# A change to a kernel

A Trainium2 kernel in raw Bass for eight cores. Each change is traced through the code before it is run; then its result is given, and at the end why.

## The inputs

From the reference program:

~~~python
D_MODEL = 1024
BATCH = 8
SEQ = 2048
DEPTH = 1
DEC_BATCH = 128
DEC_SEQ = 1
PAST_LEN = 16384
PAGE_SIZE = 128
LRU_WIDTH = 768
N_LRU_BLOCKS = 6
LRU_BLOCK = LRU_WIDTH // N_LRU_BLOCKS
LRU_CONV = 4
LRU_C = 8.0
SC_WIDTH = 768
SC_GROUPS = 6
SC_CONV = 3
N_MEM = 256
XA_HEADS = 4
XA_HEAD_DIM = 128
XA_WIDTH = XA_HEADS * XA_HEAD_DIM
N_BRANCH = 3
EPS = 1e-6
IN_COLS = 2 * LRU_WIDTH + 4 * SC_WIDTH + 2 * XA_WIDTH + N_BRANCH * D_MODEL
SPLIT_POINTS = (
    LRU_WIDTH,
    2 * LRU_WIDTH,
    2 * LRU_WIDTH + SC_WIDTH,
    2 * LRU_WIDTH + 2 * SC_WIDTH,
    2 * LRU_WIDTH + 3 * SC_WIDTH,
    2 * LRU_WIDTH + 4 * SC_WIDTH,
    2 * LRU_WIDTH + 4 * SC_WIDTH + XA_WIDTH,
    2 * LRU_WIDTH + 4 * SC_WIDTH + 2 * XA_WIDTH,
)
kernel_name = "hawk_shortconv_memxattn_step"
def setup_inputs(seed: int = 0) -> dict:
    key = jax.random.key(seed)
    ks = jax.random.split(key, 32)
    f32 = jnp.float32
    nrm = lambda k, shape, s: (jax.random.normal(k, shape, f32) * s)
    x_prompt = nrm(ks[0], (BATCH, SEQ, D_MODEL), 1.0)
    x_sample = nrm(ks[1], (DEC_BATCH, DEC_SEQ, D_MODEL), 1.0)
    cache_mem_k = nrm(ks[2], (DEPTH, DEC_BATCH, N_MEM, XA_HEADS, XA_HEAD_DIM), 1.0)
    cache_mem_v = nrm(ks[3], (DEPTH, DEC_BATCH, N_MEM, XA_HEADS, XA_HEAD_DIM), 1.0)
    state_lru_h = nrm(ks[4], (DEPTH, DEC_BATCH, LRU_WIDTH), 0.5)
    state_lru_conv = nrm(ks[5], (DEPTH, DEC_BATCH, LRU_CONV - 1, LRU_WIDTH), 1.0)
    state_sconv = nrm(ks[6], (DEPTH, DEC_BATCH, SC_CONV - 1, SC_WIDTH), 1.0)
    mem_prompt = nrm(ks[7], (BATCH, N_MEM, D_MODEL), 1.0)
    norm_g = 1.0 + nrm(ks[8], (DEPTH, D_MODEL), 0.02)
    mem_norm_g = 1.0 + nrm(ks[9], (DEPTH, D_MODEL), 0.02)
    w_in = nrm(ks[10], (DEPTH, D_MODEL, IN_COLS), D_MODEL ** -0.5)
    lru_conv_w = nrm(ks[11], (DEPTH, LRU_CONV, LRU_WIDTH), LRU_CONV ** -0.5)
    lru_conv_b = nrm(ks[12], (DEPTH, LRU_WIDTH), 0.01)
    lru_wa = nrm(ks[13], (DEPTH, N_LRU_BLOCKS, LRU_BLOCK, LRU_BLOCK), LRU_BLOCK ** -0.5)
    lru_ba = nrm(ks[14], (DEPTH, LRU_WIDTH), 0.01)
    lru_wx = nrm(ks[15], (DEPTH, N_LRU_BLOCKS, LRU_BLOCK, LRU_BLOCK), LRU_BLOCK ** -0.5)
    lru_bx = nrm(ks[16], (DEPTH, LRU_WIDTH), 0.01)
    a_c = jax.random.uniform(ks[17], (DEPTH, LRU_WIDTH), f32, 0.9, 0.999)
    a0 = a_c ** (1.0 / LRU_C)
    lru_lambda = jnp.log(a0) - jnp.log1p(-a0)
    lru_wo = nrm(ks[18], (DEPTH, LRU_WIDTH, D_MODEL), LRU_WIDTH ** -0.5)
    sconv_w = nrm(ks[19], (DEPTH, SC_CONV, SC_WIDTH), SC_CONV ** -0.5)
    sconv_wo = nrm(ks[20], (DEPTH, SC_WIDTH, D_MODEL), SC_WIDTH ** -0.5)
    xa_wk = nrm(ks[21], (DEPTH, D_MODEL, XA_WIDTH), D_MODEL ** -0.5)
    xa_wv = nrm(ks[22], (DEPTH, D_MODEL, XA_WIDTH), D_MODEL ** -0.5)
    xa_wo = nrm(ks[23], (DEPTH, XA_WIDTH, D_MODEL), XA_WIDTH ** -0.5)
    w_out = nrm(ks[24], (DEPTH, D_MODEL, D_MODEL), D_MODEL ** -0.5)
    final_norm_g = 1.0 + nrm(ks[25], (D_MODEL,), 0.02)
    return {
        "x_prompt": x_prompt, "x_sample": x_sample,
        "cache_mem_k": cache_mem_k, "cache_mem_v": cache_mem_v,
        "state_lru_h": state_lru_h, "state_lru_conv": state_lru_conv,
        "state_sconv": state_sconv, "mem_prompt": mem_prompt,
        "norm_g": norm_g, "mem_norm_g": mem_norm_g, "w_in": w_in,
        "lru_conv_w": lru_conv_w, "lru_conv_b": lru_conv_b,
        "lru_wa": lru_wa, "lru_ba": lru_ba, "lru_wx": lru_wx, "lru_bx": lru_bx,
        "lru_lambda": lru_lambda, "lru_wo": lru_wo,
        "sconv_w": sconv_w, "sconv_wo": sconv_wo,
        "xa_wk": xa_wk, "xa_wv": xa_wv, "xa_wo": xa_wo,
        "w_out": w_out, "final_norm_g": final_norm_g,
    }
~~~

## The kernel

This version passes the check below. Parts that the changes do not touch are left out, as marked.

~~~python
import itertools
import math
from contextlib import ExitStack
import numpy as np
import concourse.bass as bass
import concourse.mybir as mybir
from concourse.bass_utils import run_bass_kernel_spmd
F32 = mybir.dt.float32
BF16 = mybir.dt.bfloat16
AF = mybir.ActivationFunctionType
ALU = mybir.AluOpType
AX = mybir.AxisListType
NCORES = 8
T = 2048
TS = 16
TT = T + TS
D = 1024
KC = 8
W = 768
NCH = 6
NM = 256
XW = 512
IN_COLS = 8704
EPS = 1e-6
SCALE = 1.0 / math.sqrt(128.0)
C_LX, C_LG, C_SB, C_SCG, C_SH, C_SG, C_Q, C_QG, C_MG = 0, 768, 1536, 2304, 3072, 3840, 4608, 5120, 5632
JORD = (1, 5, 0, 2, 3, 4, 6, 7)
EXTRA = (("g", 0), ("g", 1), ("q", 2), ("g", 2), ("q", 3), ("g", 3))
def weight_plan():
    def blk(c):
        return ("in", c)
# ... lines 32 to 36 left out
    for n in range(NCH):
        plan.append((f"A{n}", [blk(C_LX + n * 128), blk(C_LG + n * 128)]))
        plan.append((f"G{n}", [blk(C_SG + n * 128), extra[n]]))
        plan.append((f"B{n}", [blk(C_SCG + n * 128), blk(C_SH + n * 128)]))
    for j in JORD:
        plan.append((f"Mg{j}", [blk(C_MG + x * 1024 + j * 128) for x in range(3)]))
        plan.append((f"Mo{j}", [("lwo", j), ("swo", j), ("xwo", j)]))
    plan.append(("xo0", [("xwo", j) for j in range(4)]))
    plan.append(("xo1", [("xwo", j) for j in range(4, 8)]))
    return plan
PIECE = {"in": (8, 128), "lwo": (6, 128), "swo": (6, 128), "xwo": (4, 128)}
WPLAN = weight_plan()
WL_N = sum(128 * PIECE[kind][0] * PIECE[kind][1] for _, ps in WPLAN for kind, _ in ps)
NSLOT = 4
SLOT_E = 3072
class Tok:
    __slots__ = ("name", "w", "r", "over")
    def __init__(self, name="", over=()):
        self.name = name
        self.w = None
        self.r = {}
        self.over = list(over)
class Stream:
    def __init__(self, key, sem):
        self.key = key
        self.sem = sem
        self.cnt = 0
        self.seen = {}
        self.ops = []
        self.pending = False
class Sched:
    def __init__(self, nc):
        self.nc = nc
        self.sems = {}
        self.streams = {}
        self.dma_cnt = {}
    def add_stream(self, key, sem):
        self.sems[key] = sem
        self.streams[key] = Stream(key, sem)
    def add_dma_sem(self, key, sem):
        self.sems[key] = sem
        self.dma_cnt[key] = 0
    def _needs(self, st, reads, writes):
        needs = {}
        def need(ev):
            if ev is None:
                return
            k, v = ev
            if needs.get(k, 0) < v:
                needs[k] = v
# ... lines 87 to 116 left out
        def run(eng, waits=waits, fn=fn, inc=inc):
            for k, v in waits:
                eng.wait_ge(sems[k], v)
            ins = fn(eng)
            if inc:
                ins.then_inc(sem, 1)
# ... lines 123 to 129 left out
    def dma(self, key, semkey, out, in_, reads=(), writes=(), nowait=False, after=(), **kw):
        st = self.streams[key]
        waits = [] if nowait else self._needs(st, list(reads) + list(after), writes)
        self.dma_cnt[semkey] += 16
        ev = (semkey, self.dma_cnt[semkey])
        sems = self.sems
        def run(eng, waits=waits):
            for k, v in waits:
                eng.wait_ge(sems[k], v)
            eng.dma_start(out=out, in_=in_, **kw).then_inc(sems[semkey], 16)
        st.ops.append(run)
        for t in writes:
            t.w = ev
            t.r = {}
        for t in reads:
            if t.r.get(semkey, 0) < ev[1]:
                t.r[semkey] = ev[1]
    def wait_dma(self, keys, semkey):
        v = self.dma_cnt[semkey]
        sems = self.sems
        for k in keys:
            st = self.streams[k]
            if v and st.seen.get(semkey, 0) < v:
                st.seen[semkey] = v
                st.ops.append(lambda eng, v=v: eng.wait_ge(sems[semkey], v))
# ... lines 155 to 172 left out
            def run(eng, waits=waits):
                for kk, v in waits:
                    eng.wait_ge(sems[kk], v)
# ... lines 176 to 180 left out
        def mk(key):
            def body(eng):
                for o in ss[key].ops:
                    o(eng)
            return body
# ... lines 186 to 190 left out
def build_program():
    nc = bass.Bass("TRN2", target_bir_lowering=False)
    def din(name, shape):
        return nc.dram_tensor(name, shape, F32, kind="ExternalInput").ap()
    def dout(name, shape):
        return nc.dram_tensor(name, shape, F32, kind="ExternalOutput").ap()
# ... lines 197 to 210 left out
    qsd = nc.dram_tensor("qsd", [TS, XW], BF16, kind="Internal").ap()
# ... lines 212 to 219 left out
    with es:
        def sb(name, shape, dt):
            return es.enter_context(nc.sbuf_tensor(name, shape, dt))
# ... lines 223 to 236 left out
        SIT = SIT_t[:].rearrange("p (n s b) -> p n s b", n=NCH, s=8)
# ... lines 238 to 240 left out
        SO = SO_t[:].rearrange("p (a b) -> p a b", a=NCH)
# ... lines 242 to 244 left out
        RW = 26120
        R = sb("R", [128, RW], F32)
        def carve(off_b, nelem, dt):
            assert off_b % 4 == 0
            if dt == F32:
                assert off_b // 4 + nelem <= RW, (off_b, nelem)
                return R[:, off_b // 4: off_b // 4 + nelem]
            assert nelem % 2 == 0 and off_b // 4 + nelem // 2 <= RW, (off_b, nelem)
            return R[:, off_b // 4: off_b // 4 + nelem // 2].bitcast(BF16)
        SLOT_B = SLOT_E * 2
        Z0 = NSLOT * SLOT_B
        O_WAB = Z0
        O_LXP = O_WAB + 3072
        O_XC = O_LXP + 8208
        O_SCG = O_XC + 8192
        O_CINP = O_SCG + 4096
        O_THR = O_CINP + 8208
        O_THI = O_THR + 8192
        O_A2 = O_THI + 8192
        O_KT = O_A2 + 8192
        O_VB = O_KT + 2048
        O_QT = O_VB + 2048
        O_PTE = O_QT + 8192
        O_RD = O_PTE + 4096
        O_QS = O_RD + 4096
        O_SQG = O_QS + 1024
        assert O_SQG + 2048 <= RW * 4
        PP = [es.enter_context(nc.psum_tensor(f"PP{i}", [128, 1024], F32)) for i in range(3)]
        PQ = es.enter_context(nc.psum_tensor("PQ", [128, 1024], F32))
        PS, PX = PQ[:, 0:512], PQ[:, 512:1024]
# ... lines 275 to 278 left out
        S = Sched(nc)
        for k in ["pe", "act", "dve", "pool", "sp"]:
            S.add_stream(k, es.enter_context(nc.semaphore("s_" + k)))
        NXB = 9
        NXR = 16
        dsem_names = (["cst", "wab", "wkv", "out", "wo", "fg", "prm", "kv0", "kv1"] + [f"x{i}" for i in range(NXB)] + [f"k{i}" for i in range(2)] + ["qb0", "qb1", "qsd"]
                      + [f"v{i}" for i in range(6)] + [f"ws{i}" for i in range(NSLOT)] + [f"fl{i}" for i in range(NXR)]
                      + [f"yo{i}" for i in range(5)] + [f"xq{i}" for i in range(1, NXB)])
        for k in dsem_names:
            S.add_dma_sem(k, es.enter_context(nc.semaphore("d_" + k)))
        block = es.enter_context(nc.Block())
        state = {"pp": 0}
        def next_pp():
            i = state["pp"] % 3
            state["pp"] += 1
            return PP[i], tPP[i]
        slots = [carve(i * SLOT_B, SLOT_E, BF16) for i in range(NSLOT)]
        tslot = [Tok(f"slot{i}") for i in range(NSLOT)]
        wtiles, WT = [], {}
        w_off = 0
        for name, ps in WPLAN:
# ... lines 300 to 304 left out
            assert e_off <= SLOT_E, e_off
            WT[name] = len(wtiles)
            wtiles.append((w_off, e_off, lst))
            w_off += 128 * e_off
        wstate = {"issued": 0, "cap": WT["B5"]}
        def w_issue_upto(i, after=()):
            while wstate["issued"] <= min(i, wstate["cap"], len(wtiles) - 1):
                j = wstate["issued"]
                sl = j % NSLOT
                off, width, _ = wtiles[j]
                src = wl[off:off + 128 * width].rearrange("(p e) -> p e", p=128)
                S.dma("pool", f"ws{sl}", slots[sl][:, 0:width], src, writes=[tslot[sl]], after=after)
                wstate["issued"] += 1
        def w_get(name):
            i = WT[name]
            assert wstate["issued"] > i, name
            sl = i % NSLOT
            views = []
            for (off, kc, ncols) in wtiles[i][2]:
                v = slots[sl][:, off:off + kc * ncols].rearrange("p (k c) -> p k c", k=kc)
                views.append([v[:, k, :] for k in range(kc)])
            return views, tslot[sl]
        def mm_group(out_ap, pairs, reads, wtok, last_inc=True):
            n = len(pairs)
            for i, (l, r) in enumerate(pairs):
                S.op("pe", lambda e, l=l, r=r, i=i: e.matmul(out_ap, l, r, start=(i == 0), stop=(i == n - 1)),
                     reads=reads, writes=[wtok], inc=(last_inc and i == n - 1))
        HALF = 1024
# ... lines 333 to 335 left out
        NT = len(tiles)
        t_uTi = [Tok(f"uT{i}") for i in range(17)]
        t_uTh = [Tok("uTh0"), Tok("uTh1")]
        def u_toks(lo, hi):
            if lo >= T:
                return [t_uTi[16]]
            return t_uTi[lo // 128: hi // 128]
        def unit(lhs, arr, lo, reads):
            pp, tk = next_pp()
            for b in range(2):
                pairs = [(lhs[k], arr[:, k, lo + b * 512: lo + (b + 1) * 512]) for k in range(len(lhs))]
                mm_group(pp[:, b * 512:(b + 1) * 512], pairs, reads, tk, last_inc=(b == 1))
            return pp, tk
        def uunit(lhs, h, wtk):
            return unit(lhs, uT, h * HALF, [wtk] + u_toks(h * HALF, (h + 1) * HALF))
        def samp_mm(out_ap, lhs, wtk, bank_tok, inc=True):
            mm_group(out_ap, [(lhs[k], uT[:, k, T:TT]) for k in range(KC)], [wtk, t_uTi[16]], bank_tok, last_inc=inc)
# ... lines 353 to 374 left out
        def x_load(ti, after=(), queue="sp"):
            src, nr, kind, c0 = tiles[ti]
            S.dma(queue, f"x{ti % NXB}" if queue == "sp" else f"xq{ti}", xbuf[ti % NXB][0:nr, :], src, writes=[t_x[ti % NXB]], after=after)
        def n_sq(ti):
            src, nr, kind, c0 = tiles[ti]
            xb_, tx = xbuf[ti % NXB], t_x[ti % NXB]
            S.op("act", lambda e, xb_=xb_, nr=nr, ti=ti: e.activation(out=junk[0:nr, :], in_=xb_[0:nr, :], func=AF.Square,
                                                                      accum_out=stat[0:nr, ti:ti + 1]),
                 reads=[tx, t_stat], writes=[t_st0[ti], t_junk])
            S.op("act", lambda e, nr=nr, ti=ti: e.activation(out=stat[0:nr, ti:ti + 1], in_=stat[0:nr, ti:ti + 1], func=AF.Sqrt,
                                                             scale=1.0 / D, bias=epst[0:nr, 0:1]),
                 reads=[t_st0[ti], t_eps], writes=[t_st0[ti]])
        def n_scale(ti):
            src, nr, kind, c0 = tiles[ti]
            xb_, tx = xbuf[ti % NXB], t_x[ti % NXB]
            xn_, txn = xnb[ti % 4], t_xn[ti % 4]
            S.op("dve", lambda e, nr=nr, ti=ti: e.reciprocal(out=stat[0:nr, ti:ti + 1], in_=stat[0:nr, ti:ti + 1]),
                 reads=[t_st0[ti]], writes=[t_st0[ti]])
            S.op("dve", lambda e, xb_=xb_, xn_=xn_, nr=nr, ti=ti: e.tensor_scalar(out=xn_[0:nr, :], in0=xb_[0:nr, :],
                                                                                scalar1=stat[0:nr, ti:ti + 1], scalar2=None,
                                                                                op0=ALU.mult),
                 reads=[tx, t_st0[ti]], writes=[txn])
        def n_tr(ti):
            src, nr, kind, c0 = tiles[ti]
            xn_, txn = xnb[ti % 4], t_xn[ti % 4]
            bankb, tbank = (PXb, tPX) if ti % 2 == 0 else (PSb, tPS)
            for kc in range(KC):
                S.op("pe", lambda e, xn_=xn_, nr=nr, kc=kc, bankb=bankb: e.transpose(bankb[:, kc * 128: kc * 128 + nr],
                                                                                    xn_[0:nr, kc * 128:(kc + 1) * 128],
                                                                                    identb[0:nr, 0:nr]),
                     reads=[txn, t_identb], writes=[tbank], inc=(kc == KC - 1))
        def n_copy(ti):
            src, nr, kind, c0 = tiles[ti]
            bankb, tbank = (PXb, tPX) if ti % 2 == 0 else (PSb, tPS)
            pview = bankb.rearrange("p (k t) -> p k t", k=KC)[:, :, 0:nr]
            dst = (uT if kind == "u" else mnT)[:, :, c0:c0 + nr]
            gcols = pT[:, 0:8] if kind == "u" else pT[:, 8:16]
            tdst = t_uTi[ti] if kind == "u" else t_mnT
            S.op("dve", lambda e, dst=dst, pview=pview, gcols=gcols, nr=nr: e.tensor_tensor(
                out=dst, in0=pview, in1=gcols.unsqueeze(2).to_broadcast([128, KC, nr]), op=ALU.mult),
                reads=[tbank, t_pT], writes=[tdst])
# ... lines 416 to 429 left out
        x_load(1, queue="pool")
# ... lines 431 to 440 left out
        x_load(8, queue="pool")
        S.op("act", lambda e: e.activation(out=stat2[:, 0:1], in_=epst[:], func=AF.Sqrt), reads=[t_eps, t_sm], writes=[t_sm])
        def dv_derive():
            S.op("act", lambda e: e.activation(out=dv[:, 0:6], in_=pT[:, 58:64], func=AF.Exp, scale=-1.0),
                 reads=[t_pT], writes=[t_dv])
            S.op("act", lambda e: e.activation(out=dv[:, 6:12], in_=dv[:, 0:6], func=AF.Ln, bias=1.0, scale=1.0),
                 reads=[t_dv], writes=[t_dv])
            S.op("dve", lambda e: e.tensor_scalar(out=dv[:, 0:6], in0=dv[:, 6:12], scalar1=-4.0, scalar2=None, op0=ALU.mult),
                 reads=[t_dv], writes=[t_dv])
            S.op("dve", lambda e: e.tensor_scalar(out=dv[:, 6:12], in0=dv[:, 6:12], scalar1=-8.0, scalar2=None, op0=ALU.mult),
                 reads=[t_dv], writes=[t_dv])
            S.op("dve", lambda e: e.tensor_scalar(out=dv[:, 12:24], in0=pT[:, 46:58], scalar1=0.5, scalar2=None, op0=ALU.mult),
                 reads=[t_pT, t_dv], writes=[t_dv])
# ... lines 454 to 457 left out
        def start_unit(name, i0, cnt_):
            views, wtk = w_get(name)
            pp, tk = next_pp()
            su_pp[name, i0] = (pp, tk)
            c0, c1 = i0 * 128, (i0 + cnt_) * 128
            for b in range(2):
                pairs = [(views[b][k], uT[:, k, c0:c1]) for k in range(KC)]
                mm_group(pp[:, b * 512:b * 512 + c1 - c0], pairs, [wtk] + u_toks(c0, c1), tk, last_inc=(b == 1))
        def start_copy(name, i0, cnt_):
# ... lines 467 to 470 left out
            if name == "q0":
                S.op("act", lambda e: e.copy(out=qT[:, :, c0:c1], in_=src), reads=[tk], writes=[t_qT[0][g], t_qT[1][g]])
            elif name != "sb23":
                n0 = int(name[2])
                S.op("act", lambda e: e.copy(out=gB[:, n0:n0 + 2, c0:c1], in_=src), reads=[tk],
                     writes=[t_gB[n0][g // 2], t_gB[n0 + 1][g // 2]])
            else:
                S.op("dve", lambda e: e.tensor_copy(gB[:, 2:4, c0:c1], src), reads=[tk],
                     writes=[t_gB[2][g // 2], t_gB[3][g // 2]])
        def w_done(name):
            w_issue_upto(WT[name] + NSLOT)
        t_awake = tPP[2]
        def awake(cnt):
            for i in range(cnt):
                S.op("pe", lambda e: e.matmul(PP[2][:, 0:128], onesb[:], onesb[:], start=True, stop=True),
                     reads=[t_ones], writes=[t_awake], inc=(i == cnt - 1))
        SU = ("q0", "sb01", "sb23", "sb45")
        START = (
# ... lines 489 to 495 left out
        for step in START.split():
            what = step[0]
            ti, *u_ = [int(v) for v in step[1:].split(".")]
            if what == "q":
                n_sq(ti)
            elif what == "c":
                n_scale(ti)
            elif what == "e":
                n_copy(ti)
            elif what == "a":
                awake(ti)
            elif what == "u":
                start_unit(SU[ti], *u_)
            elif what == "k":
                start_copy(SU[ti], *u_)
            else:
# ... lines 512 to 518 left out
                if ti == 18:
# ... lines 520 to 524 left out
                    S.op("act", lambda e, pps=pps: e.copy(out=qs_tok[0:TS, 0:256], in_=pps[0:TS, 0:256]), reads=[tks],
                         writes=[t_qs])
                    w_done("q0")
        for i_, nm in enumerate(SU[1:]):
            v_, tk_ = w_get(nm)
# ... lines 530 to 533 left out
        for nm in SU[1:]:
            w_done(nm)
        dv_derive()
        kb = xnb[0].rearrange("p (k t) -> p k t", k=2)
# ... lines 538 to 564 left out
        def gate_unit(lhs, wtk, c, h):
            pp, tk = uunit(lhs, h, wtk)
            S.op("act", lambda e: e.activation(out=og[:, c, h * HALF:(h + 1) * HALF], in_=pp[:], func=AF.Silu),
                 reads=[tk], writes=[t_og[c][2 * h], t_og[c][2 * h + 1]])
# ... lines 569 to 579 left out
        t_xcb = [Tok("xcb0"), Tok("xcb1")]
        t_sil = [Tok("sil0"), Tok("sil1")]
        t_thr = [Tok("thr0", over=[t_x[0]]), Tok("thr1", over=[t_x[1]])]
        t_thi = [Tok("thi0", over=[t_x[2]]), Tok("thi1", over=[t_x[3]])]
# ... lines 584 to 594 left out
        def att_s1(i):
            h, g = att[i]
            pe_, tpe = pTe[i % 2], t_pTe[i % 2]
            pp, tk = next_pp()
            for mc in range(2):
                mm_group(pp[:, mc * 512:(mc + 1) * 512],
                         [(kT[:, h, mc * 128:(mc + 1) * 128], qT[:, h % 2, g * 512:(g + 1) * 512])],
                         [t_kT, t_qT[h % 2][g]], tk, last_inc=(mc == 1))
            S.op("act", lambda e: e.activation(out=pe_, in_=pp[:].rearrange("p (k t) -> p k t", k=2), func=AF.Exp, scale=SCALE),
                 reads=[tk], writes=[tpe])
        def att_s2(i):
            h, g = att[i]
            pe_, tpe = pTe[i % 2], t_pTe[i % 2]
            rd, trd = rden[i % 2], t_rden[i % 2]
            mm_group(PS[:, :], [(vb[:, mc, h * 128:(h + 1) * 128], pe_[:, mc, :]) for mc in range(2)], [t_vb, tpe], tPS)
            mm_group(PX[:, :], [(onesb[:], pe_[:, mc, :]) for mc in range(2)], [t_ones, tpe], tPX)
            S.op("act", lambda e: e.activation(out=rd, in_=PX[:, :], func=AF.Ln), reads=[tPX], writes=[trd])
            S.op("act", lambda e: e.activation(out=rd, in_=rd, func=AF.Exp, scale=-1.0), reads=[trd], writes=[trd])
        def att_s3(i):
            h, g = att[i]
            c0 = g * 512
            rd, trd = rden[i % 2], t_rden[i % 2]
            S.op("dve", lambda e: e.tensor_tensor(out=rd, in0=PS[:, :], in1=rd, op=ALU.mult), reads=[tPS, trd], writes=[trd])
            S.op("dve", lambda e: e.tensor_tensor(out=og[:, h, c0:c0 + 512], in0=rd, in1=og[:, h, c0:c0 + 512], op=ALU.mult),
                 reads=[trd, t_og[h][g]], writes=[t_og[h][g]])
        att_q = {0: [0, 1], 1: [2, 3, 4], 2: [5, 6, 7], 3: [8, 9], 4: [10, 11], 5: [12, 13, 14, 15]}
        def lx_unit(n, h, lhs, wtk):
            lo = h * HALF
            pp, tk = uunit(lhs, h, wtk)
            S.op("act", lambda e: e.copy(out=lxp[:, 3 + lo:3 + lo + HALF], in_=pp[:]), reads=[tk], writes=[t_lxp[h]])
            S.op("act", lambda e: e.activation(out=xc[:, lo:lo + HALF], in_=lxp[:, lo:lo + HALF], func=AF.Identity,
                                               scale=pT[:, 16 + n:17 + n], bias=pT[:, 40 + n:41 + n]),
                 reads=t_lxp[0:h + 1] + [t_pT], writes=[t_xc[h]])
        def conv4(n, h):
            lo = h * HALF
            for k in range(1, 4):
                S.op("dve", lambda e, k=k: e.scalar_tensor_tensor(out=xc[:, lo:lo + HALF], in0=lxp[:, lo + k:lo + k + HALF],
                                                                  scalar=pT[:, 16 + k * 6 + n:17 + k * 6 + n],
                                                                  in1=xc[:, lo:lo + HALF], op0=ALU.mult, op1=ALU.add),
                     reads=t_lxp[0:h + 1] + [t_xc[h]], writes=[t_xc[h]])
            if h == 1:
                S.op("pool", lambda e: e.tensor_copy(SO[:, n, 0:3], lxp[:, T:T + 3]), reads=[t_lxp[1]], writes=[t_SO])
        def cast_xc(n, h):
            lo = h * HALF
            S.op("act", lambda e: e.copy(out=xcb[h], in_=xc[:, lo:lo + HALF]), reads=[t_xc[h]], writes=[t_xcb[h]])
# ... lines 640 to 653 left out
        def decay(n, h):
            sl = slice(h * HALF, (h + 1) * HALF)
            S.op("act", lambda e: e.activation(out=a2b[:, sl], in_=thr[:, sl], func=AF.Exp, scale=dv[:, 6 + n:7 + n],
                                               bias=dv[:, 6 + n:7 + n]),
                 reads=[t_thr[h], t_dv], writes=[t_a2[h]])
            S.op("act", lambda e: e.activation(out=thr[:, sl], in_=thr[:, sl], func=AF.Exp, scale=dv[:, n:n + 1],
                                               bias=dv[:, n:n + 1]),
                 reads=[t_thr[h], t_dv], writes=[t_thr[h]])
            S.op("dve", lambda e: e.tensor_scalar(out=a2b[:, sl], in0=a2b[:, sl], scalar1=1.0, scalar2=-1.0, op0=ALU.min,
                                                  op1=ALU.mult),
                 reads=[t_a2[h]], writes=[t_a2[h]])
        def root(n, h):
            sl = slice(h * HALF, (h + 1) * HALF)
            S.op("act", lambda e: e.activation(out=a2b[:, sl], in_=a2b[:, sl], func=AF.Sqrt, bias=1.0, scale=1.0),
                 reads=[t_a2[h]], writes=[t_a2[h]])
        def gated(n, h):
            sl = slice(h * HALF, (h + 1) * HALF)
            S.op("dve", lambda e: e.scalar_tensor_tensor(out=thi[:, sl], in0=thi[:, sl], scalar=1.0, in1=xc[:, sl],
                                                         op0=ALU.add, op1=ALU.mult),
                 reads=[t_thi[h], t_xc[h]], writes=[t_thi[h]])
        def tail_A(n, h):
            sl = slice(h * HALF, (h + 1) * HALF)
            lo = h * HALF
            S.op("dve", lambda e: e.scalar_tensor_tensor(out=thi[:, sl], in0=a2b[:, sl], scalar=0.5, in1=thi[:, sl],
                                                         op0=ALU.mult, op1=ALU.mult),
                 reads=[t_a2[h], t_thi[h]], writes=[t_thi[h]])
            init = 0.0 if h == 0 else a2b[:, lo - 1:lo]
            S.op("dve", lambda e: e.tensor_tensor_scan(out=a2b[:, sl], data0=thr[:, sl], data1=thi[:, sl], initial=init,
                                                       op0=ALU.mult, op1=ALU.add),
                 reads=[t_thr[h], t_thi[h]] + ([t_a2[0]] if h else []), writes=[t_a2[h]])
            S.op("dve", lambda e: e.tensor_tensor(out=gA[:, n, sl], in0=a2b[:, sl], in1=gA[:, n, sl], op=ALU.mult),
                 reads=[t_a2[h], t_gA[n][h]], writes=[t_gA[n][h]])
            if h == 1:
                S.op("pool", lambda e: e.tensor_copy(SO[:, n, 3:4], a2b[:, T - 1:T]), reads=[t_a2[1]], writes=[t_SO])
        def sc_unit(n, h, lhs, wtk):
            lo = h * HALF
            pp, tk = uunit(lhs, h, wtk)
            S.op("act", lambda e: e.copy(out=cinp[:, 2 + lo:2 + lo + HALF], in_=pp[:]), reads=[tk], writes=[t_cinp[h]])
        sh_pp = {}
        def sh_unit(n, h, lhs, wtk):
            sh_pp[h] = uunit(lhs, h, wtk)
        def sh_prod(n, h):
            lo = h * HALF
            pp, tk = sh_pp[h]
            S.op("dve", lambda e: e.tensor_tensor(out=cinp[:, 2 + lo:2 + lo + HALF], in0=pp[:], in1=cinp[:, 2 + lo:2 + lo + HALF],
                                                  op=ALU.mult),
                 reads=[tk, t_cinp[h]], writes=[t_cinp[h]])
        def sh_taps(n, h):
            lo = h * HALF
            S.op("dve", lambda e: e.tensor_scalar(out=cy, in0=cinp[:, lo:lo + HALF], scalar1=pT[:, 64 + n:65 + n], scalar2=None,
                                                  op0=ALU.mult),
                 reads=t_cinp[0:h + 1] + [t_pT], writes=[t_cy])
            for k in range(1, 3):
                S.op("dve", lambda e, k=k: e.scalar_tensor_tensor(out=cy, in0=cinp[:, lo + k:lo + k + HALF],
                                                                  scalar=pT[:, 64 + k * 6 + n:65 + k * 6 + n], in1=cy,
                                                                  op0=ALU.mult, op1=ALU.add),
                     reads=t_cinp[0:h + 1] + [t_cy], writes=[t_cy])
        def sh_out(n, h):
            lo = h * HALF
            S.op("dve", lambda e: e.tensor_tensor(out=cy, in0=cy, in1=sil[h], op=ALU.mult), reads=[t_cy, t_sil[h]],
                 writes=[t_cy])
            S.op("dve", lambda e: e.tensor_tensor(out=gB[:, n, lo:lo + HALF], in0=cy, in1=gB[:, n, lo:lo + HALF], op=ALU.mult),
                 reads=[t_cy, t_gB[n][h]], writes=[t_gB[n][h]])
            if h == 1:
                S.op("pool", lambda e: e.tensor_copy(SO[:, n, 4:6], cinp[:, T:T + 2]), reads=[t_cinp[1]], writes=[t_SO])
        def lg_unit(n, h, lhs, wtk):
            lo = h * HALF
            pp, tk = uunit(lhs, h, wtk)
            S.op("act", lambda e: e.activation(out=gA[:, n, lo:lo + HALF], in_=pp[:], func=AF.Silu), reads=[tk],
                 writes=[t_gA[n][h]])
        def sg_unit(n, h, lhs, wtk):
            pp, tk = uunit(lhs, h, wtk)
            S.op("act", lambda e: e.activation(out=sil[h], in_=pp[:], func=AF.Silu), reads=[tk], writes=[t_sil[h]])
        def q_unit(c, h, lhs, wtk):
            lo = h * HALF
            pp, tk = uunit(lhs, h, wtk)
            S.op("act", lambda e: e.copy(out=qT[:, c % 2, lo:lo + HALF], in_=pp[:]), reads=[tk],
                 writes=[t_qT[c % 2][2 * h], t_qT[c % 2][2 * h + 1]])
        for n in range(NCH):
# ... lines 733 to 736 left out
            conv4(n, 1)
            if n:
                tail_A(n - 1, 0)
                tail_A(n - 1, 1)
            lg_unit(n, 0, vlg, ta)
            lg_unit(n, 1, vlg, ta)
            cast_xc(n, 0)
            cast_xc(n, 1)
            vsx, tg = w_get(f"G{n}")
            sg_unit(n, 0, vsx[0], tg)
            gates(n, 0)
            gated(n, 0)
            sg_unit(n, 1, vsx[0], tg)
            xk, xc_ = EXTRA[n]
            def extra(h):
                if xk == "g":
                    gate_unit(vsx[1], tg, xc_, h)
                else:
                    q_unit(xc_, h, vsx[1], tg)
            extra(0)
            gates(n, 1)
            gated(n, 1)
            extra(1)
            samp_mm(PS[:, 0:TS], vlx, ta, tPS, inc=False)
            samp_mm(PS[:, TS:2 * TS], vlg, ta, tPS, inc=False)
            samp_mm(PS[:, 2 * TS:3 * TS], vsx[0], tg, tPS)
            if xk == "g":
                samp_mm(PX[:, 0:TS], vsx[1], tg, tPX)
            else:
                mm_group(PX[0:TS, 0:128], [(uT[:, k, T:TT], vsx[1][k]) for k in range(KC)], [tg, t_uTi[16]], tPX)
            S.op("act", lambda e, n=n: e.copy(out=samp[:, n, 0:3, :], in_=PS[:, 0:3 * TS].rearrange("p (s b) -> p s b", s=3)),
                 reads=[tPS], writes=[t_samp[n]])
            if xk == "g":
                S.op("act", lambda e, xc_=xc_: e.activation(out=sqg[:, xc_, :], in_=PX[:, 0:TS], func=AF.Silu), reads=[tPX],
                     writes=[t_sqg])
            else:
                S.op("act", lambda e, xc_=xc_: e.copy(out=qs_tok[0:TS, xc_ * 128:(xc_ + 1) * 128], in_=PX[0:TS, 0:128]),
                     reads=[tPX], writes=[t_qs])
            if n == NCH - 1:
                wstate["cap"] = WT[f"Mo{JORD[0]}"]
                tslot[WT[f"Mg{JORD[0]}"] % NSLOT].over = [t_xcb[1]]
                w_done(f"A{n}")
            else:
                w_done(f"A{n}")
                w_done(f"G{n}")
            (vsc, vsh), tb = w_get(f"B{n}")
            aq = list(att_q[n])
            four = len(aq) == 4
            att_s1(aq[0])
            decay(n, 0)
            sc_unit(n, 0, vsc, tb)
            att_s2(aq[0])
            if four:
                att_s1(aq[1])
            sh_unit(n, 0, vsh, tb)
            att_s3(aq[0])
            sh_prod(n, 0)
            if four:
                att_s2(aq[1])
                att_s3(aq[1])
            sh_taps(n, 0)
            rest = aq[2:] if four else aq[1:]
            att_s1(rest[0])
            decay(n, 1)
            sc_unit(n, 1, vsc, tb)
            att_s2(rest[0])
            att_s3(rest[0])
            sh_out(n, 0)
            if len(rest) > 1:
                att_s1(rest[1])
            sh_unit(n, 1, vsh, tb)
            sh_prod(n, 1)
            if len(rest) > 1:
                att_s2(rest[1])
                att_s3(rest[1])
            sh_taps(n, 1)
            sh_out(n, 1)
            root(n, 0)
            root(n, 1)
            ppb, tkb = next_pp()
            samp_mm(ppb[:, 0:TS], vsc, tb, tkb, inc=False)
            samp_mm(ppb[:, TS:2 * TS], vsh, tb, tkb)
            S.op("act", lambda e, n=n, ppb=ppb: e.copy(out=samp[:, n, 3:5, :],
                                                       in_=ppb[:, 0:2 * TS].rearrange("p (s b) -> p s b", s=2)),
                 reads=[tkb], writes=[t_samp[n]])
            if n < NCH - 1:
                w_done(f"B{n}")
        wstate["cap"] = len(wtiles)
        tslot[WT[f"Mg{JORD[1]}"] % NSLOT].over = [t_sil[1]]
        w_done("G5")
        w_done("B5")
        O_ST = O_XC
        st_tmp4 = carve(O_ST, NCH * 4 * TS, F32).rearrange("p (n k b) -> p n k b", n=NCH, k=4)
        off_ = O_ST + NCH * 4 * TS * 4
        def st_buf(mult_=1, dt=F32):
            nonlocal_off[0] += NCH * TS * mult_ * 4
            return carve(nonlocal_off[0] - NCH * TS * mult_ * 4, NCH * TS * mult_, dt)
        nonlocal_off = [off_]
        s_xc = st_buf()
        s_xcb = carve(nonlocal_off[0], NCH * TS, BF16)
        nonlocal_off[0] += NCH * TS * 2
        s_th = st_buf(2)
        s_e = st_buf(2)
        s_a = st_buf(2)
        s_h = st_buf()
        s_sl = st_buf(2)
        s_cy = st_buf()
        t_s4 = Tok("s4", over=t_xc)
        t_sxc, t_sth, t_se, t_sa, t_sh, t_ssl, t_scy = (Tok(x_, over=t_xc) for x_ in ("sxc", "sth", "se", "sa", "sh", "ssl", "scy"))
        def nb(ap):
            return ap.rearrange("p (n b) -> p n b", n=NCH)
        def bc(ap, cnt):
            return ap.unsqueeze(2).to_broadcast([128, cnt, TS])
        def gen_ab():
            rs = t_samp
            S.op("act", lambda e: e.activation(out=s_sl.rearrange("p (n s b) -> p n s b", n=NCH, s=2), in_=samp[:, :, 1:3, :],
                                               func=AF.Silu), reads=rs, writes=[t_ssl])
            S.op("dve", lambda e: e.tensor_copy(SIT[:, :, 3, :], samp[:, :, 0, :]), reads=rs, writes=[t_SIT])
            S.op("dve", lambda e: e.tensor_tensor(out=SIT[:, :, 6, :], in0=samp[:, :, 3, :], in1=samp[:, :, 4, :], op=ALU.mult),
                 reads=rs, writes=[t_SIT])
            for k in range(4):
                S.op("dve", lambda e, k=k: e.tensor_tensor(out=st_tmp4[:, :, k, :], in0=SIT[:, :, k, :],
                                                           in1=bc(pT[:, 16 + k * 6:22 + k * 6], NCH), op=ALU.mult),
                     reads=[t_SIT, t_pT], writes=[t_s4])
            S.op("dve", lambda e: e.tensor_reduce(out=nb(s_xc), in_=st_tmp4.rearrange("p n k b -> p n b k"), axis=AX.X, op=ALU.add),
                 reads=[t_s4], writes=[t_sxc])
            S.op("dve", lambda e: e.tensor_tensor(out=nb(s_xc), in0=nb(s_xc), in1=bc(pT[:, 40:46], NCH), op=ALU.add),
                 reads=[t_sxc, t_pT], writes=[t_sxc])
            S.op("dve", lambda e: e.tensor_copy(s_xcb, s_xc), reads=[t_sxc], writes=[t_sxc])
            yield
            for gi in range(2):
                for n in range(NCH):
                    c_ = (gi * NCH + n) * TS
                    S.op("pe", lambda e, gi=gi, n=n, c_=c_: e.matmul(PS[:, c_:c_ + TS], wab[:, gi, n, :],
                                                                    s_xcb[:, n * TS:(n + 1) * TS], start=True, stop=True),
                         reads=[t_wab, t_sxc], writes=[tPS], inc=(gi == 1 and n == NCH - 1))
            v12 = lambda ap: ap.rearrange("p (g b) -> p g b", g=12)
            S.op("dve", lambda e: e.scalar_tensor_tensor(out=v12(s_th), in0=v12(PS[:, 0:12 * TS]), scalar=0.5,
                                                         in1=bc(dv[:, 12:24], 12), op0=ALU.mult, op1=ALU.add),
                 reads=[tPS, t_dv], writes=[t_sth])
            S.op("act", lambda e: e.activation(out=s_th, in_=s_th, func=AF.Tanh), reads=[t_sth], writes=[t_sth])
            yield
            r_, i_ = nb(s_th[:, 0:96]), nb(s_th[:, 96:192])
            S.op("dve", lambda e: e.scalar_tensor_tensor(out=nb(s_e[:, 0:96]), in0=r_, scalar=1.0, in1=bc(dv[:, 6:12], NCH),
                                                         op0=ALU.add, op1=ALU.mult), reads=[t_sth, t_dv], writes=[t_se])
            S.op("dve", lambda e: e.scalar_tensor_tensor(out=nb(s_e[:, 96:192]), in0=r_, scalar=1.0, in1=bc(dv[:, 0:6], NCH),
                                                         op0=ALU.add, op1=ALU.mult), reads=[t_sth, t_dv], writes=[t_se])
            S.op("act", lambda e: e.activation(out=s_a, in_=s_e, func=AF.Exp), reads=[t_se], writes=[t_sa])
            S.op("dve", lambda e: e.tensor_scalar(out=s_a[:, 0:96], in0=s_a[:, 0:96], scalar1=1.0, scalar2=-1.0, op0=ALU.min,
                                                  op1=ALU.mult), reads=[t_sa], writes=[t_sa])
            S.op("act", lambda e: e.activation(out=s_e[:, 0:96], in_=s_a[:, 0:96], func=AF.Sqrt, bias=1.0, scale=1.0),
                 reads=[t_sa], writes=[t_se])
            yield
            S.op("dve", lambda e: e.scalar_tensor_tensor(out=s_e[:, 0:96], in0=s_e[:, 0:96], scalar=0.5, in1=s_xc, op0=ALU.mult,
                                                         op1=ALU.mult), reads=[t_se, t_sxc], writes=[t_se])
            S.op("dve", lambda e: e.scalar_tensor_tensor(out=s_e[:, 0:96], in0=s_th[:, 96:192], scalar=1.0, in1=s_e[:, 0:96],
                                                         op0=ALU.add, op1=ALU.mult), reads=[t_se, t_sth], writes=[t_se])
            S.op("dve", lambda e: e.tensor_tensor(out=nb(s_h), in0=nb(s_a[:, 96:192]), in1=SIT[:, :, 7, :], op=ALU.mult),
                 reads=[t_sa, t_SIT], writes=[t_sh])
            S.op("dve", lambda e: e.tensor_tensor(out=s_h, in0=s_h, in1=s_e[:, 0:96], op=ALU.add), reads=[t_sh, t_se],
                 writes=[t_sh])
            sl4 = s_sl.rearrange("p (n s b) -> p n s b", n=NCH, s=2)
            S.op("dve", lambda e: e.tensor_tensor(out=gA[:, :, T:TT], in0=nb(s_h), in1=sl4[:, :, 0, :], op=ALU.mult),
                 reads=[t_sh, t_ssl], writes=[t_gA[n][2] for n in range(NCH)])
            yield
            for k in range(3):
# ... lines 903 to 917 left out
        O_WO = O_THI
        O_FG = O_CINP + 8208 + 1248
        Kb = [carve(O_WO + i * 4096, 1024, F32).rearrange("p (c f) -> p c f", c=2) for i in range(2)]
        PT = carve(O_WO + 8192, 2 * 64, BF16).rearrange("p (c x) -> p c x", c=2)
# ... lines 922 to 925 left out
        NVB = 6
# ... lines 927 to 935 left out
        def k_load(b):
            S.dma("sp", f"k{b % 2}", Kb[b % 2], ck[b].rearrange("(m c) f -> m c f", c=2), writes=[t_Kb[b % 2]])
        def v_load(b):
            S.dma("pool", f"v{b % NVB}", Vb[b % NVB], cv[b].rearrange("(m c) f -> m c f", c=2), writes=[t_Vb[b % NVB]])
        def q_load(b):
            S.dma("sp", f"qb{b % 2}", qb[b % 2], qsd[b].partition_broadcast(128), reads=[t_qsd], writes=[t_qb[b % 2]])
# ... lines 942 to 1000 left out
        for j in range(KC):
            a_, b_ = Z0 + j * TT * 2, Z0 + (j + 1) * TT * 2
            dead_j = [t for (u0, u1, ts_) in lay if u0 < b_ and a_ < u1 for t in ts_]
            t_mT.append([Tok(f"mT{j}{r}", over=dead_j) for r in range(3)])
        wo = carve(O_WO, KC * D, BF16).rearrange("p (k c) -> p k c", k=KC)
        t_wo = Tok("wo", over=t_Kb + t_Vb + [t_PT, t_Sall, t_E, t_P])
        dead_c = [t_kT, t_vb] + t_qT[0] + t_qT[1] + t_pTe + t_rden
        NTH = 3
        thb = [carve(O_KT + i * 4096, 1024, F32) for i in range(NTH)]
        tacc = [carve(O_KT + 12288 + i * 4096, 1024, F32) for i in range(2)]
        t_th = [Tok(f"th{i}", over=dead_c) for i in range(NTH)]
        t_acc = [Tok(f"acc{i}", over=dead_c) for i in range(2)]
        fgb = carve(O_FG, 1024, F32)
        t_fgb = Tok("fgb", over=t_thr)
        ths = carve(O_FG + 4096, 8 * 48, F32).rearrange("p (j x) -> p j x", j=8)
        accs = carve(O_FG + 4096 + 1536, 8 * TS, F32).rearrange("p (j b) -> p j b", j=8)
        tzs = carve(O_FG + 4096 + 1536 + 512, 2 * TS, F32)
        t_ths, t_accs, t_tzs = Tok("ths", over=t_thr), Tok("accs", over=t_thr), Tok("tzs", over=t_thr)
        assert O_FG + 4096 + 1536 + 512 + 128 <= O_WO
        t_arr = {"u0": Tok("du0"), "u1": Tok("du1"), "b0": Tok("db0"), "b1": Tok("db1")}
        gsrc = [(gA, NCH), (gB, NCH), (og, 4)]
        xorder = [2, 1, 0]
        cnt = {"t": 0}
        def g_toks(x, h):
            if x == 2:
                return [t_og[c][2 * h + q_] for c in range(4) for q_ in range(2)]
            return [(t_gA if x == 0 else t_gB)[n][h] for n in range(NCH)]
        def merge_x(j, h, xi, vg, tg, vo, to):
            lo, hi = h * HALF, (h + 1) * HALF
            acc, tacc_ = tacc[h], t_acc[h]
            x = xorder[xi]
            garr, nk = gsrc[x]
            th_, tth = thb[cnt["t"] % NTH], t_th[cnt["t"] % NTH]
            cnt["t"] += 1
            pp, tk = unit(vg[x], uT, lo, [tg, t_arr[f"u{h}"]] + u_toks(lo, hi))
            S.op("act", lambda e, pp=pp, th_=th_: e.activation(out=th_, in_=pp[:], func=AF.Tanh, scale=0.5),
                 reads=[tk], writes=[tth])
            zp_, tkz = unit(vo[x], garr, lo, [to, t_arr[f"b{h}"]] + g_toks(x, h))
            zp = zp_[:]
            if xi == 0:
                S.op("dve", lambda e, th_=th_, zp=zp: e.scalar_tensor_tensor(out=acc, in0=th_, scalar=1.0, in1=zp,
                                                                             op0=ALU.add, op1=ALU.mult),
                     reads=[tth, tkz], writes=[tacc_])
                return
            S.op("dve", lambda e, th_=th_, zp=zp: e.scalar_tensor_tensor(out=th_, in0=th_, scalar=1.0, in1=zp,
                                                                        op0=ALU.add, op1=ALU.mult),
                 reads=[tth, tkz], writes=[tth])
            if xi == 1:
                S.op("pool", lambda e, th_=th_: e.tensor_tensor(out=acc, in0=acc, in1=th_, op=ALU.add),
                     reads=[tth, tacc_], writes=[tacc_])
            else:
                S.op("pool", lambda e, th_=th_: e.tensor_tensor(out=mT[:, j, lo:hi], in0=acc, in1=th_, op=ALU.add),
                     reads=[tth, tacc_], writes=[t_mT[j][h]])
        def merge_sample(j, vg, tg, vo, to):
            for x in range(3):
                samp_mm(PS[:, x * TS:(x + 1) * TS], vg[x], tg, tPS, inc=False)
            for x in range(2):
                mm_group(PS[:, (3 + x) * TS:(4 + x) * TS], [(vo[x][k], gsrc[x][0][:, k, T:TT]) for k in range(NCH)],
                         [to] + [(t_gA if x == 0 else t_gB)[n][2] for n in range(NCH)], tPS, last_inc=(x == 1))
            S.op("act", lambda e: e.activation(out=ths[:, j, :], in_=PS[:, 0:3 * TS], func=AF.Tanh, scale=0.5),
                 reads=[tPS], writes=[t_ths])
            S.op("dve", lambda e: e.scalar_tensor_tensor(out=tzs, in0=ths[:, j, 0:2 * TS], scalar=1.0, in1=PS[:, 3 * TS:5 * TS],
                                                         op0=ALU.add, op1=ALU.mult), reads=[tPS, t_ths], writes=[t_tzs])
            S.op("dve", lambda e: e.tensor_tensor(out=accs[:, j, :], in0=tzs[:, 0:TS], in1=tzs[:, TS:2 * TS], op=ALU.add),
                 reads=[t_tzs], writes=[t_accs])
        sgen = itertools.chain(gen_ab(), gen_sample())
        late = []
        for j in JORD:
            vg, tg = w_get(f"Mg{j}")
            vo, to = w_get(f"Mo{j}")
            w_ = (vg, tg, vo, to)
            if j == JORD[0]:
                for xi in range(3):
                    for h in range(2):
                        merge_x(j, h, xi, *w_)
                        if xi == 0:
                            tail_A(NCH - 1, h)
                        if (xi, h) == (0, 1):
                            k_load(0)
                            k_load(1)
                            S.dma("sp", "qsd", qsd[:, :], qs_tok[0:TS, :], reads=[t_qs], writes=[t_qsd])
                            q_load(0)
                            q_load(1)
                        if (xi, h) in ((1, 1), (2, 1)):
                            next(sgen, None)
                late.append((j, w_))
            else:
                for h in range(2):
                    for xi in range(3):
                        merge_x(j, h, xi, *w_)
                        next(sgen, None)
                        if late and (h, xi) == (1, 0):
                            j0, w0 = late.pop()
                            merge_sample(j0, *w0)
                            w_done(f"Mg{j0}")
                            w_done(f"Mo{j0}")
                merge_sample(j, *w_)
            if j == 3:
                S.dma("sp", "fg", fgb, final_norm_g.partition_broadcast(128), writes=[t_fgb])
            if j not in (JORD[0], JORD[-1]):
                w_done(f"Mg{j}")
                w_done(f"Mo{j}")
        for _ in sgen:
            pass
        xr, t_xr = [], []
        for h in range(2):
            for arr_t, nk, key in ((uT_t, 8, "u"), (gA_t, 6, "b"), (gB_t, 6, "b"), (og_t, 4, "b")):
                if h == 1 and key != "u":
                    continue
                a32 = arr_t[:].bitcast(F32).rearrange("p (k t) -> p k t", k=nk)
                for i in range(nk // 2):
                    xr.append(a32[:, 2 * i:2 * i + 2, h * 512:(h + 1) * 512])
                    t_xr.append(Tok(f"xr{len(xr)}", over=[t_arr[f"{key}{h}"]]))
        assert len(xr) == NXR
        yr = [carve(O_KT + i * 4096, 1024, F32) for i in range(4)]
        t_yr = [Tok(f"yr{i}", over=t_th + t_acc) for i in range(4)]
        ftiles = [(xp[i * 128:(i + 1) * 128, :], y_p[i * 128:(i + 1) * 128, :], 128, i * 128) for i in range(16)]
        ftiles.insert(8, (xs[:, :], y_s[:, :], TS, T))
        NF = len(ftiles)
        t_stF = [Tok(f"stF{i}") for i in range(NF)]
        def f_load(ti):
            src, dst, nr, c0 = ftiles[ti]
            S.dma("sp", f"fl{ti % NXR}", xr[ti % NXR][0:nr], src.rearrange("p (a c) -> p a c", a=2), writes=[t_xr[ti % NXR]])
        def f_mm(ti):
            src, dst, nr, c0 = ftiles[ti]
            xr_, txr = xr[ti % NXR], t_xr[ti % NXR]
            yr_, tyr = yr[ti % 4], t_yr[ti % 4]
            r = 2 if c0 >= T else c0 // HALF
            pp, tk = next_pp()
            for b in range(2):
                pairs = [(mT[:, k, c0:c0 + nr], wo[:, k, b * 512:(b + 1) * 512]) for k in range(KC)]
                mm_group(pp[0:nr, b * 512:(b + 1) * 512], pairs, [t_mT[k][r] for k in range(KC)] + [t_wo], tk, last_inc=(b == 1))
            S.op("dve", lambda e: e.scalar_tensor_tensor(
                out=yr_[0:nr, :].rearrange("p (a c) -> p a c", a=2), in0=pp[0:nr, :].rearrange("p (a c) -> p a c", a=2),
                scalar=0.5, in1=xr_[0:nr], op0=ALU.mult, op1=ALU.add),
                reads=[tk, txr], writes=[tyr])
        ycs = carve(O_FG + 4096, 8 * TS, F32).rearrange("p (j b) -> p j b", j=8)
        t_ycs = Tok("ycs", over=[t_ths])
        def s_mm():
            pp, tk = next_pp()
            for j in range(8):
                mm_group(pp[:, j * TS:(j + 1) * TS], [(wo[:, k, j * 128:(j + 1) * 128], mT[:, k, T:TT]) for k in range(KC)],
                         [t_mT[k][2] for k in range(KC)] + [t_wo], tk, last_inc=(j == 7))
            S.op("act", lambda e: e.copy(out=ycs, in_=pp[:, 0:8 * TS].rearrange("p (j b) -> p j b", j=8)), reads=[tk],
                 writes=[t_ycs])
        def s_tr(ti):
            xr_, txr = xr[ti % NXR], t_xr[ti % NXR]
            yr_, tyr = yr[ti % 4], t_yr[ti % 4]
            pp, tk = next_pp()
            for j in range(8):
                S.op("pe", lambda e, j=j: e.transpose(pp[0:TS, j * 128:(j + 1) * 128], ycs[:, j, :], ident[:, :]),
                     reads=[t_ycs, t_ident], writes=[tk], inc=(j == 7))
            S.op("dve", lambda e: e.scalar_tensor_tensor(
                out=yr_[0:TS, :].rearrange("p (a c) -> p a c", a=2), in0=pp[0:TS, :].rearrange("p (a c) -> p a c", a=2),
                scalar=0.5, in1=xr_[0:TS], op0=ALU.mult, op1=ALU.add),
                reads=[tk, txr], writes=[tyr])
# ... lines 1157 to 1183 left out
        def f_sq(ti):
            src, dst, nr, c0 = ftiles[ti]
            xr_, txr = xr[ti % NXR], t_xr[ti % NXR]
            yr_, tyr = yr[ti % 4], t_yr[ti % 4]
            col = 32 + ti
            S.op("act", lambda e: e.activation(out=xr_[0:nr], in_=yr_[0:nr, :].rearrange("p (a c) -> p a c", a=2), func=AF.Square,
                                               accum_out=stat2[0:nr, col:col + 1]),
                 reads=[tyr, t_sm], writes=[txr, t_stF[ti]])
            S.op("act", lambda e: e.activation(out=stat2[0:nr, col:col + 1], in_=stat2[0:nr, col:col + 1], func=AF.Sqrt,
                                               scale=1.0 / D, bias=epst[0:nr, 0:1]),
                 reads=[t_stF[ti], t_eps], writes=[t_stF[ti]])
        def f_out(ti):
            src, dst, nr, c0 = ftiles[ti]
            yr_, tyr = yr[ti % 4], t_yr[ti % 4]
            col = 32 + ti
            S.op("dve", lambda e: e.reciprocal(out=stat2[0:nr, col:col + 1], in_=stat2[0:nr, col:col + 1]),
                 reads=[t_stF[ti]], writes=[t_stF[ti]])
            S.op("dve", lambda e: e.scalar_tensor_tensor(
                out=yr_[0:nr, :], in0=yr_[0:nr, :], scalar=stat2[0:nr, col:col + 1], in1=fgb[0:nr, :], op0=ALU.mult, op1=ALU.mult),
                reads=[tyr, t_stF[ti], t_fgb], writes=[tyr])
            S.dma("sp", f"yo{ti % 4}", dst, yr_[0:nr, :], reads=[tyr])
        def sample_out():
            for i_ in range(2):
                vxo, txo = w_get(f"xo{i_}")
                for jj in range(4):
                    j = 4 * i_ + jj
                    mm_group(PS[:, j * TS:(j + 1) * TS], [(vxo[jj][k], og[:, k, T:TT]) for k in range(4)],
                             [txo] + [t_og[c][4] for c in range(4)], tPS, last_inc=(j == 7))
            S.op("dve", lambda e: e.scalar_tensor_tensor(out=ths[:, :, 0:TS], in0=ths[:, :, 2 * TS:3 * TS], scalar=1.0,
                                                         in1=PS[:, 0:8 * TS].rearrange("p (j b) -> p j b", j=8), op0=ALU.add,
                                                         op1=ALU.mult), reads=[tPS, t_ths], writes=[t_ths])
            S.op("dve", lambda e: e.tensor_tensor(out=mT[:, :, T:TT], in0=ths[:, :, 0:TS], in1=accs, op=ALU.add),
                 reads=[t_ths, t_accs], writes=[t_mT[j][2] for j in range(8)])
# ... lines 1217 to 1238 left out
_CACHE = {}
def _get_program():
    if "nc" not in _CACHE:
        _CACHE["nc"] = build_program()
    return _CACHE["nc"]
# ... lines 1244 to 1303 left out
~~~

## The check

Each version is built for the chip and then run in the instruction-level simulator with its race detector on. The run must end, and the outputs must be finite and agree with the reference within bounds. A version can fail by a data race, a semaphore race, a deadlock, NaN or inf, wrong values, a read of memory that it has not written, or a refusal by the build. The simulator fills memory that was never written with NaN and refuses most reads of bytes that still belong to an earlier tile. The race detector takes semaphore waits and drains, with what follows from them, as order. Queue order serves between TensorE's matmuls and transposes, except in the row-tile case below; on another engine it does not order a compute instruction's write after an earlier compute instruction's read, whatever the distance. It also counts as data races, when nothing orders them, two engines on one PSUM bank and 32-partition quadrant, reads included; two matmuls from different row tiles of one tiling mode into one bank and quadrant; and two Pool instructions in which different Q7 cores both read or both write the same 16 partitions, the cores being counted from each operand's start partition. A wait on an engine's compute instruction covers its earlier compute instructions. Most reads of SBUF or PSUM bytes last written under another tensor's name are refused, padding included.

## Change 1, to the kernel above

~~~diff
--- before.py
+++ after.py
@@ -809,8 +809,9 @@
             if len(rest) > 1:
                 att_s2(rest[1])
                 att_s3(rest[1])
-            sh_taps(n, 1)
-            sh_out(n, 1)
+            if n < NCH - 1:
+                sh_taps(n, 1)
+                sh_out(n, 1)
             root(n, 0)
             root(n, 1)
             ppb, tkb = next_pp()
@@ -821,10 +822,6 @@
                  reads=[tkb], writes=[t_samp[n]])
             if n < NCH - 1:
                 w_done(f"B{n}")
-        wstate["cap"] = len(wtiles)
-        tslot[WT[f"Mg{JORD[1]}"] % NSLOT].over = [t_sil[1]]
-        w_done("G5")
-        w_done("B5")
         O_ST = O_XC
         st_tmp4 = carve(O_ST, NCH * 4 * TS, F32).rearrange("p (n k b) -> p n k b", n=NCH, k=4)
         off_ = O_ST + NCH * 4 * TS * 4
@@ -1073,9 +1070,17 @@
                 for xi in range(3):
                     for h in range(2):
                         merge_x(j, h, xi, *w_)
-                        if xi == 0:
+                        if (xi, h) == (0, 0):
+                            sh_taps(NCH - 1, 1)
+                        elif (xi, h) == (0, 1):
+                            sh_out(NCH - 1, 1)
+                            wstate["cap"] = len(wtiles)
+                            tslot[WT[f"Mg{JORD[1]}"] % NSLOT].over = [t_sil[1]]
+                            w_done("G5")
+                            w_done("B5")
+                        elif xi == 1:
                             tail_A(NCH - 1, h)
-                        if (xi, h) == (0, 1):
+                        if (xi, h) == (1, 1):
                             k_load(0)
                             k_load(1)
                             S.dma("sp", "qsd", qsd[:, :], qs_tok[0:TS, :], reads=[t_qs], writes=[t_qsd])
~~~

### Trace

1. The diff, in order.
   - Hunk 1: in the `for n in range(NCH)` body, `sh_taps(n, 1)` and `sh_out(n, 1)` become conditional on `n < NCH - 1`. They touch `cy`, `cinp`, `sil[1]`, `gB[:, n, 1024:2048]`, `SO[:, n, 4:6]`.
   - Hunk 2: the block after that loop goes: `wstate["cap"] = len(wtiles)`, the `over = [t_sil[1]]` of the slot of `Mg5`, `w_done("G5")`, `w_done("B5")`.
   - Hunk 3, in the merge of `j == JORD[0]` (j = 1): `sh_taps(5, 1)` comes after `merge_x` (0,0). `sh_out(5, 1)` and the removed block come after (0,1). `tail_A(5, h)` moves from xi = 0 to xi = 1. `k_load`, the `qsd` store and `q_load` move from (0,1) to (1,1).
   No PSUM bank, shape, semaphore or buffer is new.

2. Emission order in the first merge after the change:
   - merge(0,0), taps(5,1)
   - merge(0,1), sh_out(5,1), cap/over/w_done
   - merge(1,0), tail_A(5,0)
   - merge(1,1), tail_A(5,1), k_load(0), k_load(1), qsd store, q_load(0), q_load(1), next(sgen)
   - merge(2,0), merge(2,1), next(sgen).
   For n = 0 to 4 the loop body is as before, since 0..4 < 5.

3. Do the merges read gated arrays before they are finished? `xorder = [2, 1, 0]`, so xi = 0 reads `og`, xi = 1 reads `gB`, xi = 2 reads `gA`. `g_toks(1, 1)` lists `t_gB[n][1]` for all n, including `t_gB[5][1]`, which `sh_out(5, 1)` writes after (0,1). Merge (1,1) is emitted later, so its reads see that event. `gB[5]` half 0 comes from `sh_out(5, 0)` in the loop. `gA[5]` halves 0 and 1 are written by `tail_A` after (1,0) and (1,1), and first read at (2,0) and (2,1). Each producer precedes its consumer.

4. Weight slots. A, G and B tiles carry two pieces of 8×128 = 2048 elements; an Mg tile carries 3072, the full slot; an Mo tile (6+6+4)×128 = 2048. With b = WT["B5"]: A5 = b−2, G5 = b−1, Mg1 = b+1, Mo1 = b+2, Mg5 = b+3, Mo5 = b+4. In n = 5, `cap` becomes WT["Mo1"] and `w_done("A5")` issues up to b−2+4 = b+2. So Mg1 and Mo1 are queued before the merge, and `w_get("Mg1")` and `w_get("Mo1")` satisfy `assert wstate["issued"] > i`.

5. Is Mg5 queued before `w_get("Mg5")`? At (0,1) the cap is lifted, `w_done("G5")` issues up to b+3 and `w_done("B5")` up to b+4. Both precede the second trip of `for j in JORD`, so its two asserts hold. No printed call between the old place and the new one issues a tile: j = 1 skips the final `w_done` pair, and its own release waits for `late` in the next trip.

6. Does Mg5 overwrite `sil[1]` while `sh_out(5, 1)` still needs it? Mg5 goes to slot (b+3) mod 4, which is that of G5. The 2048 spare bytes at the tail of that slot hold `sil[0]`, 1024 BF16, last read by `sh_out(5, 0)`; the line `over = [t_sil[1]]` makes the load wait for the DVE read of `sil[1]`, which comes later on DVE. The read of `sil[1]` is now emitted after merge (0,1), but the cap stays at Mo1 until then, and the `over` is set after `sh_out`. The DMA is therefore recorded after the DVE read, with that token listed. Moving the weight block along with `sh_out` is what keeps this right; left in place it would have been recorded before that DVE read.

7. Is `cinp` or `cy` overwritten between the old and new places? Byte offsets: Z0 = 24576, O_LXP 27648, O_XC 35856, O_SCG 44048, O_CINP 48144, O_THR 56352, O_THI 64544, O_A2 72736, O_KT 80928. The `thb` and `tacc` buffers fill O_KT to O_KT+20480 = 101408, which is KT, VB, QT, PTE and RD exactly. `cinp` is outside that. The carve of `cy` is left out. It is live together with `rden` and `pTe` in the loop (`sh_taps(n, 0)` precedes `att_s1(rest[0])`, and `sh_out(n, 0)` follows `att_s3`), so it cannot share their bytes in a passing kernel.

8. mT writes. Tile j lies at 24576 + 4128j. mT[1] is 28704 to 32832, inside LXP, whose readers (`lx_unit`, conv4, SO copy) are all before the merge. mT[5] is 45216 to 49344, over SCG and the head of `cinp`, written at xi = 2 of the second trip. Its Pool instruction waits for `th_` written by DVE after `sh_out(5, 1)` in DVE order, and a wait on an engine's compute instruction covers its earlier compute instructions. The tail of `cinp`, read by Pool in `tensor_copy(SO[:, n, 4:6], ...)`, is under mT[7], the last j, with `over=dead_j`; the `lay` list is left out, but its tokens pick up the later events because they are consulted at write time.

9. `tail_A` a step later. It reads `thr`, `thi`, `a2b`. Kb covers O_THI to O_THI+8192, that is `thi`; both `k_load` calls come after `tail_A(5, 1)` in (1,1), the same relative order as in the old (0,1). `ths`, `accs` and `tzs` lie over `thr` with `over=t_thr`; their first write is `merge_sample`, in the second trip. `fgb` is loaded at j = 3. The carve of `qb` is left out, but `q_load` keeps its place after `tail_A(5, 1)`.

10. Does the first `next(sgen)` now meet unfinished work? It is still at (1,1), after `tail_A(5, 1)`. Its buffers total 1536+384+192+3×768+384+768+384 = 5952 bytes from O_XC, below the 8192 of `xc`. `xc` was last read by `gated(5, 1)` in the loop, and the tokens carry `over=t_xc`. The delayed ops do not read `xc`, so nothing new overlaps. gen_sample is partly left out; it starts only after gen_ab's several yields, so after the moved work.

11. Deadlock? The DVE queue runs acc0, taps, acc1, sh_out, th2, tail_A(5,0), and so on. taps and sh_out need `cinp`, `sil[1]`, `gB`, all produced in the loop. Pool runs the SO copy (after DVE `sh_prod`), then the Mg5 DMA (waits for PE readers of G5 and DVE `sh_out`), the Mo5 DMA, then the add of (1,0). The th ring of three: th0, th1, th2, th0, th1, th2; at (2,1) ACT waits for Pool's add of (1,0), which needs only DVE and earlier Pool work. DVE's `sh_out` waits for no later Pool op. No cycle forms. PP rotation is untouched, since taps and sh_out read no PSUM.

12. Neighbours on one engine: taps writes `cy` after `sh_out(5, 0)` read it, with `t_cy` in its `writes`; the scan at h = 1 keeps `t_a2[0]` in its reads. The bodies of `_needs` and `op` are partly left out, but every SBUF operand of the moved instructions is declared in their `reads` and `writes`, except the pT taps of k = 1, 2, which were written at the start and stay constant.

13. Weighing: the riskiest new access is the late read of `sil[1]`, which the load of Mg5 has to wait for, closed by the cap remaining at Mo1 until after `sh_out(NCH - 1, 1)`. Next is `tail_A` against `k_load`, closed by the move of both to (1,1). What remains open is the left-out carves and `over` lists. The forecast is a pass.

Verdict before the run: it passes the check (chance of passing: 90 in 100).

### Result

The version passed the check.

## Why change 1 passed

A near version failed with a data race:

~~~text
RaceCondition: Single-core race (core 0)
READ(R) without proper synchronization with prior op WRITE(R) that updates d_qb0 to 16, but this READ only waited on d_qb0 >= 0. The prior op is SDMA packets on HWDGE queue of SP (qSPDynamicHW) engines 0,1,2,3,4,5,6,7,8,9,10,11,12,13,14,15 (#19 on engine 0).
Prior Instruction I-7032 :  SP DMACopy out=[dt.bfloat16@R_set+36752:[[52240, 128], [1, 512]]] in=[dt.bfloat16@qsd_set:[[0, 128], [1, 512]]] queue=qSPDynamicHW mode=Copy oob_is_err=True cce_op=AluOpType.bypass single_packet=False ant_dge_precooked=True  update:S[d_qb0]+=16
[cut]
~~~

From that version to this one:

~~~diff
--- before.py
+++ after.py
@@ -1081,5 +1081,5 @@
                         elif xi == 1:
                             tail_A(NCH - 1, h)
-                        if (xi, h) == (0, 1):
+                        if (xi, h) == (1, 1):
                             k_load(0)
                             k_load(1)
~~~

The easiest place to break is the moved `tail_A(NCH - 1, h)`: it reads `thi` and `a2b`, whose bytes the sample loads reuse. What keeps it right is `if (xi, h) == (1, 1):`, which puts `k_load` and `q_load` after `tail_A(5, 1)`.

The near version leaves that test at `(0, 1)` while `tail_A` runs at `xi == 1`. Its message gives the `q_load` destination as `R_set+36752` in bfloat16 elements, or byte 73504, with a row of 52240 elements, or 104480 bytes. `a2b` starts at 72736, so the 1024 bytes up to 74528 lie in its first half. The racing read is not printed in full. Likely it is `in0=a2b[:, sl]` in `tail_A(5, 0)`: that op declares `t_a2` and `t_thi`, never the `qb` token, so it waits for "d_qb0 >= 0". `Kb` from `O_THI` covers `thi` in the same way (no message shown).

The rule comes from the code: each op waits only for events already recorded on the tokens it names, so the reusing DMA must be emitted after the old data's last reader. The message confirms that nothing else orders the pair.

The load of Mg5 is ordered likewise: the cap is lifted only after `sh_out(NCH - 1, 1)`, so that it waits for the DVE read of `sil[1]`.

On a chip. No chip run of this version is shown, and a pass in the simulator leaves that open.

The trace in hindsight. The forecast was right. Step 9 decided it: it places `Kb` on the 8192 bytes of `thi` and notes that "both `k_load` calls come after `tail_A(5, 1)`". The recounted offsets, slots, the 5952-byte sum and the th ring agree. One detail is false: step 11 counts `gB` among the inputs "all produced in the loop", but `start_copy` writes the `gB` input of `sh_out(5, 1)` before that loop. It is ready all the same, so the step's conclusion stands. Step 9 held the place of `qb` open; the near message settles it inside `a2b`, so `q_load` needed the same order. Step 13 ranked `sil[1]` above this pair; both orders hold. Steps 8 and 10 lean on the unseen `lay` and gen_sample, step 7 infers `cy` from liveness, and step 12 takes the pT columns as constant. The pass settles these for the checker only.

To carry over. When the last reader of a reused buffer moves later under a scheduler that waits only on recorded token events, check by byte range that every load or weight prefetch into those bytes is emitted after it.
